# A change to a kernel

A Trainium2 kernel in raw Bass. Each change is traced through the code before it is run; then its result is given, and at the end why.

## The inputs

From the reference program:

~~~python
D_MODEL = 1024
BATCH = 1
SEQ = 512
DEPTH = 1
GRID_W = 64
CTX_LEN = 256
HEAD_DIM = 64
A_Q_HEADS = D_MODEL // (2 * HEAD_DIM)
A_KV_HEADS = A_Q_HEADS // 4
B_Q_HEADS = D_MODEL // (2 * HEAD_DIM)
B_KV_HEADS = B_Q_HEADS // 4
A_Q_DIM = A_Q_HEADS * HEAD_DIM
A_KV_DIM = A_KV_HEADS * HEAD_DIM
B_Q_DIM = B_Q_HEADS * HEAD_DIM
B_KV_DIM = B_KV_HEADS * HEAD_DIM
PROJ_SIZES = (A_Q_DIM, A_KV_DIM, A_KV_DIM, B_Q_DIM, B_KV_DIM, B_KV_DIM)
IN_DIM = A_Q_DIM + 2 * A_KV_DIM + B_Q_DIM + 2 * B_KV_DIM
MIX_DIM = A_Q_DIM + B_Q_DIM
WINDOW = 128
BLOCK = 128
ROPE_THETA = 10000.0
N_GROUPS = 4
EXPERTS_PER_GROUP = 8
N_EXPERTS = N_GROUPS * EXPERTS_PER_GROUP
TOP_K_IN_GROUP = 2
EXPERT_FF = D_MODEL // 2
EPS = 1e-6
NEG_INF = -1e30
kernel_name = 'hymba_style_dual_attention_hier_moe_dit'
_drawn_inputs = setup_inputs
def setup_inputs(seed: int = 0) -> dict:
    key = jax.random.key(seed)
    ks = jax.random.split(key, 24)
    L, D = DEPTH, D_MODEL
    def normal(k, shape, scale):
        return jax.random.normal(k, shape, dtype=jnp.float32) * scale
    def gain(k, shape):
        return 1.0 + normal(k, shape, 0.02)
    return {
        'x': normal(ks[0], (BATCH, SEQ, D), 1.0),
        'c': normal(ks[1], (BATCH, D), 1.0),
        'ctx': normal(ks[2], (BATCH, CTX_LEN, D), 1.0),
        'c_ctx': normal(ks[3], (D,), 1.0),
        'w_mod': normal(ks[4], (L, D, 6 * D), 0.5 * D ** -0.5),
        'b_mod': normal(ks[5], (L, 6 * D), 0.02),
        'attn_pre_norm': gain(ks[6], (L, D)),
        'attn_post_norm': gain(ks[7], (L, D)),
        'w_in': normal(ks[8], (L, D, IN_DIM), D ** -0.5),
        'a_sink': normal(ks[9], (L, A_Q_HEADS), 0.5),
        'b_q_norm': gain(ks[10], (L, HEAD_DIM)),
        'b_k_norm': gain(ks[11], (L, HEAD_DIM)),
        'a_out_norm': gain(ks[12], (L, A_Q_DIM)),
        'b_out_norm': gain(ks[13], (L, B_Q_DIM)),
        'w_out': normal(ks[14], (L, MIX_DIM, D), MIX_DIM ** -0.5),
        'ffn_pre_norm': gain(ks[15], (L, D)),
        'ffn_post_norm': gain(ks[16], (L, D)),
        'w_group': normal(ks[17], (L, D, N_GROUPS), D ** -0.5),
        'b_group': normal(ks[18], (L, N_GROUPS), 0.01),
        'w_router': normal(ks[19], (L, D, N_EXPERTS), D ** -0.5),
        'b_router': normal(ks[20], (L, N_EXPERTS), 0.01),
        'w_gate': normal(ks[21], (L, N_EXPERTS, D, EXPERT_FF), D ** -0.5),
        'w_up': normal(ks[22], (L, N_EXPERTS, D, EXPERT_FF), D ** -0.5),
        'w_down': normal(ks[23], (L, N_EXPERTS, EXPERT_FF, D), EXPERT_FF ** -0.5),
    }
def setup_inputs(seed=0):
    import zlib
    import numpy as np
    out = dict(_drawn_inputs(seed))
    spreads = {}
    factors = {'attn_pre_norm': 3.969,
     'attn_post_norm': 3.997,
     'a_sink': 8.0,
     'b_q_norm': 8.0,
     'b_k_norm': 8.0,
     'a_out_norm': 3.803,
     'b_out_norm': 4.438,
     'ffn_post_norm': 8.0,
     'b_router': 4.312}
    for name, (base, spread) in spreads.items():
        noise = np.random.default_rng([zlib.crc32(name.encode()), seed]).standard_normal(out[name].shape)
        drawn = base * np.exp(spread * noise) if base else spread * noise
        out[name] = jnp.asarray(drawn.astype(out[name].dtype))
    for name, factor in factors.items():
        out[name] = (out[name] * factor).astype(out[name].dtype)
    return out
~~~

## The kernel

This version passes the check below. Parts that the changes do not touch are left out, as marked.

~~~python
import numpy as np
import concourse.bass as bass
from concourse import mybir
from contextlib import ExitStack
F32 = mybir.dt.float32
F32R = mybir.dt.float32r
BF16 = mybir.dt.bfloat16
I32 = mybir.dt.int32
ALU = mybir.AluOpType
ACT = mybir.ActivationFunctionType
AX = mybir.AxisListType
P = 128
D = 1024
SEQ, CTX = 512, 256
NT, NC = SEQ // P, CTX // P
KEYS = SEQ + CTX
NKB = KEYS // P
KD = D // P
IN_DIM = 1536
HD = 64
# ... lines 21 to 28 left out
CHUNK = 512
NMOD = 6 * D // CHUNK
# ... lines 31 to 33 left out
SCALE = HD ** -0.5
# ... lines 35 to 38 left out
for _name, _width in (("ident", P), ("cos", NT * HD), ("sin", NT * HD), ("selb", P), ("sel2", 2),
# ... lines 40 to 44 left out
def shape_constants():
# ... lines 46 to 50 left out
    axis = HD // 2
    inv = (THETA ** (-np.arange(0, axis, 2, dtype=np.float32) / axis)).astype(np.float32)
    tok = np.arange(SEQ)
    ang = np.concatenate([(tok // GRID_W).astype(np.float32)[:, None] * inv,
                          (tok % GRID_W).astype(np.float32)[:, None] * inv], axis=1)
    cos = np.repeat(np.cos(ang), 2, axis=1).reshape(NT, P, HD)
    sin = np.repeat(np.sin(ang), 2, axis=1).reshape(NT, P, HD)
# ... lines 58 to 60 left out
    put("selb", np.repeat((np.arange(P) % 32 == 0)[:, None], P, axis=1))
    put("sel2", np.stack([np.arange(P) % 32 == 0, np.arange(P) % 32 == 1], axis=1))
# ... lines 63 to 69 left out
def backbone_layer(nc, x, c, ctx_tok, c_ctx, w_mod, b_mod, attn_pre, attn_post, w_in, a_sink, bq_norm, bk_norm,
                   a_out, b_out, w_out, ffn_pre, ffn_post, w_group, b_group, w_router, b_router,
                   w_gate, w_up, w_down, cst_dram, out):
    KB = 1024
# ... lines 74 to 76 left out
    def at(name, shape, dt, off):
        return nc.alloc_sbuf_tensor_at(name, shape, dt, offset=BASE + off)
# ... lines 79 to 85 left out
    mslot = [at(f"mslot{j}", [P, KD, CHUNK], F32, 16 * KB * j) for j in range(4)]
    Q = at("Q", [P, HEADS, SEQ], F32R, 32 * KB)
    junk_in = at("junk_in", [P, D], F32, 144 * KB)
    V = at("V", [P, NKB, KVH * HD], F32, 64 * KB)
    pn = at("pn", [P, IN_DIM], F32, 70 * KB)
    QS = at("QS", [P, HEADS, 2 * HD], F32R, 76 * KB)
    rope_tmp = at("rope_tmp", [P, 2, 10, HD], F32, 76 * KB)
    KS = at("KS", [P, KVH, 2, 2 * HD], F32R, 84 * KB)
    gains = at("gains", [P, 10, HD], F32, 88 * KB)
    bmod = at("bmod", [NMOD, CHUNK], F32, 88 * KB + 2560)
    modrow = at("modrow", [P, CHUNK], F32, 88 * KB + 2560 + 2048)
    spad = at("spad", [P, KD, 32], F32, 88 * KB + 2560 + 4096)
    PT = [at(f"PT{j}", [P, 2, NKB, SEQ], F32, o * KB) for j, o in enumerate((70, 0))]
    mix_tmp = at("mix_tmp", [P, D], F32, 64 * KB)
    rest_tmp = at("rest_tmp", [P, D], F32, 68 * KB)
    junk = at("junk", [P, D], F32, 72 * KB)
    grp_junk = at("grp_junk", [P, 512], F32, 166 * KB)
    end_junk = at("end_junk", [P, D], F32, 120 * KB)
    mixg = at("mixg", [P, D], F32, 16 * KB)
    mixA = at("mixA", [P, D], F32, 76 * KB)
    oT = [at(f"oT{g}", [P, KD // 2, SEQ], F32, o * KB) for g, o in enumerate((24, 40))]
    win = at("win", [P, KD, IN_DIM], F32, 96 * KB)
    wout = at("wout", [P, KD, D], F32, 96 * KB)
    onat = at("onat", [P, NT, D], F32, 128 * KB)
    h2T = at("h2T", [P, KD, SEQ], F32, 128 * KB)
    hT = at("hT", [P, KD, KEYS], F32, 144 * KB)
# ... lines 112 to 119 left out
    xT = at("xT", [P, KD, P], F32, 112 * KB)
# ... lines 121 to 170 left out
    wr = keep("wr", [P, KD, NG + NE], F32)
# ... lines 172 to 175 left out
    modcol = keep("modcol", [P, 4, 2, KD], F32)
# ... lines 177 to 180 left out
    bss = keep("bss", [P, 10], F32)
# ... lines 182 to 194 left out
    with ctx:
        PS = ctx.enter_context(nc.psum_tensor("PS", [P, 8, CHUNK], F32))
        def sem(name):
            return ctx.enter_context(nc.semaphore(name))
        (x_in, stage_in, cst_in, small_in, rowgain_in, w_out_in, x_again, outs) = map(sem, (
            "x_in", "stage_in", "cst_in", "small_in", "rowgain_in", "w_out_in", "x_again", "outs"))
        wmod_in = [sem(f"wmod_in{j}") for j in range(4)]
        w_in_in = [sem(f"w_in_in{n}") for n in range(3)]
        slot_full = [sem(f"slot_full{j}_{h}") for j in range(6) for h in range(2)]
        slot_used = [sem(f"slot_used{j}_{h}") for j in range(6) for h in range(2)]
        (act_own, dve_own, pool_own, bf_ready, spad_zero, cols_done, spad_ready, ncol_ready, in_sq, in_rstd, xn_ready,
         mod_done, modrow_ready, modx_done, modx_taken, xt_done, hTx_ready, hTc_ready, qkv_done,
         pn_ready, bsq_ready, brstd_ready, roped, high_ready, heads_ready, stk_t) = map(sem, (
            "act_own", "dve_own", "pool_own", "bf_ready", "spad_zero", "cols_done", "spad_ready", "ncol_ready",
            "in_sq", "in_rstd", "xn_ready", "mod_done", "modrow_ready", "modx_done", "modx_taken",
            "xt_done", "hTx_ready", "hTc_ready", "qkv_done", "pn_ready", "bsq_ready", "brstd_ready",
            "roped", "high_ready", "heads_ready", "stk_t"))
        stk_evac = [sem("stk_evac_act"), sem("stk_evac_dve")]
# ... lines 213 to 228 left out
        end_ready = [sem("end_first_ready"), sem("end_second_ready")]
        final_added, y_half, bmod_in, sum_ready, ta_ready, ctx_in, xtx_out, xtc_out = map(sem, (
            "final_added", "y_half", "bmod_in", "sum_ready", "ta_ready", "ctx_in", "xtx_out", "xtc_out"))
        last_split, last_scat, row_done, row_taken, mixg_ready, x1_ready = map(sem, (
            "last_split", "last_scat", "row_done", "row_taken", "mixg_ready", "x1_ready"))
        block = ctx.enter_context(nc.Block())
        GROUPS = {ti: (range(6) if ti < NT else range(4, 6)) for ti in range(NT + NC)}
        TURN = [0, 1, NT, 2, 3, NT + 1]
        LAST_TURN = len(TURN) - 1
        MODS = {1: 4, 3: 6, 4: 8}
        BANKS = [3 if ti < NT else 2 for ti in TURN]
        STK = {}
        for ti in TURN:
            for g in GROUPS[ti]:
                STK[ti, g] = len(STK)
        def stk_count(upto, parity):
            return (upto + 1 - parity) // 2
        UNITS = [(pr, qt, hh) for pr in range(8) for qt in range(NT) for hh in range(2)]
        def window(pr, qt):
            return (max(0, qt - 1), min(NT - 1, qt + 1)) if pr < 4 else (0, NT - 1)
        def score_span(pr, qt):
            lo, hi = window(pr, qt)
            n = (hi - lo + 1) * P
# ... lines 252 to 254 left out
        def heads_evac(ti, parity, eng, copy):
            for g in GROUPS[ti]:
                n = STK[ti, g]
                if n % 2 != parity:
                    continue
                eng.wait_ge(stk_t, n + 1)
                src = PS[:, 3 * (TURN.index(ti) % 2) + g % 3, :]
                cols = slice(ti * P, (ti + 1) * P)
                if g < 4:
                    copy(Q[:, 4 * g:4 * g + 4, cols], src.rearrange("p (h t) -> p h t", h=4)).then_inc(stk_evac[parity], 1)
                else:
                    v = 2 * (g - 4)
                    copy(K[:, v:v + 2, :, cols],
                         src.rearrange("p (v o t) -> p v o t", v=2, o=2)).then_inc(stk_evac[parity], 1)
# ... lines 269 to 274 left out
        def _(sp):
# ... lines 276 to 290 left out
            for n in range(3):
                sp.dma_start(win[:, :, n * 512:(n + 1) * 512],
                             w_in[0][:, n * 512:(n + 1) * 512].rearrange("(k p) n -> p k n", p=P)
                             ).then_inc(w_in_in[n], 16)
            for i in range(4, NMOD):
# ... lines 296 to 312 left out
            sp.wait_ge(qkv_done, 3 * NT + 2 * NC)
# ... lines 314 to 344 left out
        def _(pe):
            mm, tr = nc.tensor.matmul, nc.tensor.transpose
# ... lines 347 to 349 left out
            def mod_chunk(i):
                pe.wait_ge(wmod_in[mod_slot(i)], 16 if i < 4 else 16 * ((i - 4) // 2 + 2))
                if i:
                    pe.wait_ge(modrow_ready, i)
                for kk in range(2):
                    for g in range(4):
                        mm(PS[32 * g:32 * g + 32, 6, :], spad[:, 2 * g + kk, :], mslot[mod_slot(i)][:, 2 * g + kk, :],
                           start=(kk == 0), stop=(kk == 1 and g > 0))
                mm(PS[0:32, 6, :], ident[0:NMOD, i:i + 1].to_broadcast([NMOD, 32]), bmod[:, :],
                   start=False, stop=True).then_inc(mod_done, 1)
            def mod_spread(i):
                pe.wait_ge(modrow_ready, i + 1)
                if i:
                    pe.wait_ge(modx_taken, i)
                else:
                    pe.wait_ge(ncol_ready, 1)
                if i // 2 in (2, 5):
                    last = mm(PS[:, 7, :], k_("selb"), modrow[:, :], start=True, stop=True)
                else:
                    for b in range(4):
                        last = mm(PS[:, 7, 2 * b:2 * b + 2], modrow[:, b * P:(b + 1) * P], k_("sel2"),
                                  start=True, stop=True)
                last.then_inc(modx_done, 1)
# ... lines 373 to 384 left out
            for i in (0, 1):
                mod_chunk(i)
                mod_spread(i)
            pe.wait_ge(xn_ready, NT + NC)
            x_transposes(range(0, KD // 2))
            mod_chunk(2)
            x_transposes(range(KD // 2, KD))
            mod_spread(2)
            mod_chunk(3)
# ... lines 394 to 428 stand in the diff
                        pe.wait_ge(stk_evac[(n - 3) % 2], (n - 3) // 2 + 1)
                    for q in range(4):
# ... lines 431 to 436 stand in the diff
                    last = mm(PS[:, 5, 0:NG + NE], modcol[:, 2, 0, k:k + 1].to_broadcast([P, P]), wr[:, k, :],
                              start=(k == 0), stop=(k == KD - 1))
                last.then_inc(row_done, 1)
            for t in range(NT + NC):
                project(t)
                if t == LAST_TURN:
# ... lines 443 to 449 stand in the diff
            mod_spread(NMOD - 1)
            pe.wait_ge(row_taken, 1)
            head_transposes(LAST_TURN)
            pe.wait_ge(stk_evac[0], stk_count(len(STK), 0))
            pe.wait_ge(stk_evac[1], stk_count(len(STK), 1))
            pe.wait_ge(modx_taken, NMOD)
            pe.wait_ge(bf_ready, 1)
            def scores(u):
                pr, qt, hh = UNITS[u]
                if u >= 2:
                    pe.wait_ge(p_ready, u - 1)
                kv, h = kv_head(pr), 2 * pr + hh
                lo, hi = window(pr, qt)
# ... lines 463 to 466 left out
                if end <= CHUNK:
                    o = S[:, 0:end].rearrange("p (a n) -> p a n", a=2)
                    a = lo * P // CTX
                    keys = lambda part: K[:, kv, part, :].rearrange("p (c n) -> p c n", n=CTX)[:, a::2 - a, :]
                else:
                    o = S[:, off:CHUNK]
                    keys = lambda part: K[:, kv, part, lo * P:(hi + 1) * P]
                mm(o, q, keys(0), start=True, stop=False)
                last = mm(o, q, keys(1), start=False, stop=not masks)
                for m, jb in masks:
                    at_ = off + (jb - lo) * P
                    last = mm(S[:, at_:at_ + P], identb[:, :], maskw[:, m, :], start=False, stop=(m, jb) == masks[-1])
                if end > CHUNK:
                    mm(S[:, CHUNK:end], q, K[:, kv, 0, SEQ:], start=True, stop=False)
                    last = mm(S[:, CHUNK:end], q, K[:, kv, 1, SEQ:], start=False, stop=True)
                last.then_inc(sc_done, 1)
            def prob_transposes(u):
                pr, qt, hh = UNITS[u]
                lo, hi = window(pr, qt)
                pe.wait_ge(p_ready, u + 1)
                if u:
                    pe.wait_ge(ptl_ready, u)
                    pe.wait_ge(ptc_ready, u)
                off, end = score_span(pr, qt)
                for n in range(hi - lo + 1):
                    tr(PS[:, 4, n * P:(n + 1) * P], Pb[:, u % 4, off + n * P:off + (n + 1) * P], ident)
                for n in range(2):
                    last = tr(PS[:, 5, n * P:(n + 1) * P], Pb[:, u % 4, end - CTX + n * P:end - CTX + (n + 1) * P], ident)
                last.then_inc(pt_done, 1)
            def values(pr, n):
# ... lines 497 to 504 left out
                for hh in range(2):
                    last = mm(PS[64 * hh:64 * hh + 64, 6, q0:q1], V[:, kb, kv * HD:(kv + 1) * HD],
# ... lines 507 to 518 left out
                for qt in range(NT):
                    last = tr(PS[:, 7, qt * P:(qt + 1) * P], onat[:, qt, pr * P:(pr + 1) * P], ident)
                last.then_inc(ont_done, 1)
            scores(0)
            scores(1)
            for u, (pr, qt, hh) in enumerate(UNITS):
                if pr >= 4:
# ... lines 526 to 535 stand in the diff
                    o_transposes(pr - 1)
            for n in range(NKB):
                values(7, n)
            o_again(6)
            def out_project(ti, g, halves=(0, 1)):
                for n in halves:
                    if ti and n == 0:
# ... lines 543 to 545 left out
                    for k in range(KD // 2):
                        last = mm(PS[:, 4 + 2 * g + n, :], oT[g][:, k, ti * P:(ti + 1) * P],
                                  wout[:, 4 * g + k, n * 512:(n + 1) * 512], start=(k == 0), stop=(k == KD // 2 - 1))
                    if n:
                        last.then_inc(proj_done[g], 1)
            def h2_transposes(ti):
# ... lines 552 to 555 left out
                for k in range(KD):
                    last = tr(PS[:, k // 4, (k % 4) * P:(k % 4 + 1) * P], x1[:, ti, k * P:(k + 1) * P], ident)
                last.then_inc(h2t_done, 1)
            def logits(ti):
# ... lines 560 to 562 left out
                for k in range(KD):
                    last = mm(PS[:, 2, ti * w:(ti + 1) * w], h2T[:, k, ti * P:(ti + 1) * P], wr[:, k, :],
                              start=(k == 0), stop=(k == KD - 1))
# ... lines 566 to 585 left out
            for ti in range(NT):
                for tj in range(ti + 1):
                    mm(PS[:, 3, ti * NE:(ti + 1) * NE], beforeb[:, :] if tj == ti else onesb[:, :],
                       maskb[:, tj, :], start=(tj == 0), stop=(tj == ti))
            for tj in range(NT):
                last = mm(PS[:, 3, NT * NE:(NT + 1) * NE], onesb[:, :], maskb[:, tj, :], start=(tj == 0), stop=(tj == NT - 1))
            last.then_inc(pos_done, 1)
            SCAT_BANKS = (6, 7, 5)
            def gather(n, ks=range(KD)):
                if 0 in ks:
                    pe.wait_ge(M_ready, n + 1)
                for k in ks:
                    for part in range(3):
                        for ti in range(NT):
                            last = mm(PS[:, k // 4, (k % 4) * P:(k % 4 + 1) * P],
# ... lines 601 to 605 left out
            def scatter(s, bank, done):
# ... lines 607 to 609 left out
                mm(o, lhs, yH[:, half], start=True, stop=False)
                mm(o, lhs, yL[:, half], start=False, stop=True).then_inc(done, 1)
            def product(m, it, between=None):
                for k in range(KD):
# ... lines 614 to 618 left out
                    for e in range(2):
                        last = mm(PS[CAP * e:CAP * (e + 1), 3 + m, :], xT[:, k, CAP * e:CAP * (e + 1)],
                                  slot[j][:, e, k % 4, :], start=(k == 0), stop=(k == KD - 1))
# ... lines 622 to 625 left out
            def expert_pair(it, more=True):
# ... lines 627 to 651 left out
                if more:
                    gather(it + 1, range(6, KD))
                pe.wait_ge(hidT_ready, it + 1)
                for f in range(KF):
                    pe.wait_ge(slot_full[8 + f], 16 * it + 16)
                    for n in range(2):
                        for e in range(2):
                            last = mm(PS[CAP * e:CAP * (e + 1), 6 + n, :], hidT[:, f, CAP * e:CAP * (e + 1)],
# ... lines 660 to 680 left out
        def _(act):
# ... lines 682 to 692 left out
            act.dma_start(gains[:, 0, :], spread(bq_norm[0], [P, HD])).then_inc(small_in, 16)
            act.dma_start(gains[:, 8, :], spread(bk_norm[0], [P, HD])).then_inc(small_in, 16)
# ... lines 695 to 700 left out
            def mod_row(i):
                act.wait_ge(mod_done, i + 1)
                if i:
                    act.wait_ge(modx_done, i)
                fn(modrow[:, :], PS[:, 6, :], ACT.Copy).then_inc(modrow_ready, 1)
            mod_row(0)
# ... lines 707 to 716 left out
            def ctx_out(ks):
                for k in ks:
                    act.wait_ge(xt_done, k + 1)
                    fn(hT[:, k, SEQ:], PS[:, 2 * (k % 3) + 1, 0:CTX], ACT.Copy).then_inc(xtc_out, 1)
            mod_row(1)
            ctx_out(range(0, KD // 2))
            mod_row(2)
            ctx_out(range(KD // 2, KD))
            mod_row(3)
            act.wait_ge(modx_taken, 4)
            act.wait_ge(xtc_out, KD)
            for k in range(KD):
                fn(hT[:, k, SEQ:], hT[:, k, SEQ:], ACT.Identity,
                   bias=modcol[:, 0, 1, k:k + 1], scale=modcol[:, 1, 1, k:k + 1]).then_inc(hTc_ready, 1)
            def heads_out(t):
                ti = TURN[t]
                if t:
                    act.wait_ge(heads_ready, 2 * t)
# ... lines 735 to 740 stand in the diff
                    else:
                        fn(pn[:, 512 + 768 * n:768 + 768 * n], PS[:, b + n, 0:256], ACT.Copy).then_inc(pn_ready, 1)
                    if t in MODS and n < 2:
                        mod_row(MODS[t] + n)
# ... lines 745 to 751 stand in the diff
                    mod_row(NMOD - 1)
                act.wait_ge(roped, t + 1)
                if ti < NT:
                    fn(QS[:, :, 0:HD].rearrange("p (g h) d -> p g h d", g=2),
                       pg[:, :, 0:512].rearrange("p g (h d) -> p g h d", d=HD), ACT.Copy)
                for g in range(2):
                    src = pg[:, g, 512:640].rearrange("p (v o d) -> p v o d", v=2, o=1).to_broadcast([P, 2, 2, HD])
                    last = fn(KS[:, 2 * g:2 * g + 2, 0, :].rearrange("p v (o d) -> p v o d", o=2), src, ACT.Copy)
                last.then_inc(high_ready, 1)
            act_copy = lambda o, i: fn(o, i, ACT.Copy)
            for t in range(NT + NC):
                heads_out(t)
            heads_evac(TURN[LAST_TURN], 0, act, act_copy)
            def context_probs(u):
                pr, qt, hh = UNITS[u]
                act.wait_ge(pt_done, u + 1)
                if pr >= 2:
                    act.wait_ge(av_done, pr - 1)
                fn(PT[pr % 2][:, hh, 4:6, qt * P:(qt + 1) * P], PS[:, 5, 0:CTX].rearrange("p (b t) -> p b t", b=2),
                   ACT.Copy).then_inc(ptc_ready, 1)
# ... lines 772 to 789 left out
            for u, (pr, qt, hh) in enumerate(UNITS):
                off, end = score_span(pr, qt)
                if u and pr >= 4:
                    context_probs(u - 1)
                act.wait_ge(nm_ready, u + 1)
                if u >= 4:
                    act.wait_ge(pt_done, u - 3)
# ... lines 797 to 807 stand in the diff
                    oT_out(pr - 2)
                if 44 <= u < 44 + NT:
                    group_squares(0, [u - 44])
            context_probs(len(UNITS) - 1)
            oT_out(6)
            o_copy(7)
            def mix_a(ti):
# ... lines 815 to 854 left out
            def xT_upper(n):
                act.wait_ge(gx_done, n * 2 + 2)
                for k in range(4, KD):
# ... lines 858 to 860 left out
            def expert_pair(it, more=True):
# ... lines 862 to 867 left out
                for n, done in enumerate((y_half, slot_used[11])):
                    act.wait_ge(done, it + 1)
# ... lines 870 to 889 left out
        def _(dve):
            V_ = nc.vector
            tt, ts, cp = V_.tensor_tensor, V_.tensor_scalar, V_.tensor_copy
            own = [0]
            def then(ins):
                own[0] += 1
                ins.then_inc(dve_own, 1)
                dve.wait_ge(dve_own, own[0])
# ... lines 898 to 903 left out
            V_.memset(onesb[:, :], 1.0).then_inc(bf_ready, 1)
            dve.wait_ge(spad_ready, 2)
            cp(ncol[:, :], PS[:, 7, 16:40]).then_inc(ncol_ready, 1)
            def mod_take(i):
                dve.wait_ge(modx_done, i + 1)
                part, half = i // 2, i % 2
                if part in (2, 5):
                    g = (g1p if part == 2 else g2p)[:, half * CHUNK:(half + 1) * CHUNK]
                    dve.wait_ge(rowgain_in, 32)
                    tt(g, PS[:, 7, :], g, ALU.mult).then_inc(modx_taken, 1)
                    return
                which = {0: 0, 1: 1, 3: 2, 4: 3}[part]
                for who in range(2):
                    src = PS[:, 7, 0:8].rearrange("p (b w) -> p b w", w=2)[:, :, who]
                    dst = modcol[:, which, who, 4 * half:4 * half + 4]
                    if which % 2 == 0:
                        last = cp(dst, src)
                    else:
                        base = 8 * (which // 2) + 4 * half
                        last = V_.scalar_tensor_tensor(out=dst, in0=src, scalar=1.0, in1=ncol[:, base:base + 4],
                                                       op0=ALU.add, op1=ALU.mult)
                last.then_inc(modx_taken, 1)
            dve.wait_ge(ncol_ready, 1)
            mod_take(0)
            dve.wait_ge(in_rstd, 1)
            for ti in range(NT):
                ts(xin[:, ti, :], xin[:, ti, :], rstd[:, S_IN + ti:S_IN + ti + 1], None, ALU.mult).then_inc(xn_ready, 1)
            mod_take(1)
            for k in range(KD):
                dve.wait_ge(xt_done, k + 1)
                cp(hT[:, k, 0:SEQ], PS[:, 2 * (k % 3), :]).then_inc(xtx_out, 1)
            dve.wait_ge(xtx_out, KD)
            for i in (2, 3):
                mod_take(i)
                dve.wait_ge(modx_taken, i + 1)
                for k in range(4 * (i - 2), 4 * (i - 1)):
                    ts(hT[:, k, 0:SEQ], hT[:, k, 0:SEQ], modcol[:, 1, 0, k:k + 1], modcol[:, 0, 0, k:k + 1],
                       ALU.mult, ALU.add).then_inc(hTx_ready, 1)
            dve.wait_ge(small_in, SMALL)
            then(ts(neg_sink[:, :], sink[:, :], -1.0, None, ALU.mult))
            cp(gains[:, 1:8, :], gains[:, 0:1, :].to_broadcast([P, 7, HD]))
            then(cp(gains[:, 9, :], gains[:, 8, :]))
            def heads(t):
                ti = TURN[t]
                latent = ti < NT
                dve.wait_ge(pn_ready, sum(BANKS[:t + 1]))
                if t:
                    dve.wait_ge(stk_t, STK[TURN[t - 1], 5] + 1)
                n0 = 0 if latent else 8
                nb = 10 - n0
                bh = pn[:, 768 + 64 * n0:768 + 640].rearrange("p (h d) -> p h d", d=HD)
                tmp = rope_tmp[:, 0, n0:10, :]
                then(tt(tmp, bh, bh, ALU.mult))
                V_.tensor_reduce(out=bss[:, n0:10], in_=tmp, axis=AX.X, op=ALU.add).then_inc(bsq_ready, 1)
                dve.wait_ge(brstd_ready, t + 1)
                then(tt(bh, bh, brs[:, n0:10].rearrange("p (h o) -> p h o", o=1).to_broadcast([P, nb, HD]), ALU.mult))
                last = tt(bh, bh, gains[:, n0:10, :], ALU.mult)
                pg = pn[:, :].rearrange("p (g s) -> p g s", g=2)
                if latent:
                    then(last)
                    qk = pg[:, :, 0:640].rearrange("p g (h d) -> p g h d", d=HD)
                    qk2 = pg[:, :, 0:640].rearrange("p g (h i w) -> p g h i w", i=HD // 2, w=2)
                    tm2 = rope_tmp[:, :, :, :].rearrange("p g h (i w) -> p g h i w", w=2)
                    a = CST["sin"][0] + ti * HD
                    sn = cst[:, a:a + HD].rearrange("p (o q i w) -> p o q i w", o=1, q=1, w=2)
                    a = CST["cos"][0] + ti * HD
                    cs = cst[:, a:a + HD].rearrange("p (o q d) -> p o q d", o=1, q=1).to_broadcast([P, 2, 10, HD])
                    for w in range(2):
                        last = tt(tm2[:, :, :, :, w], qk2[:, :, :, :, 1 - w],
                                  sn[:, :, :, :, w].to_broadcast([P, 2, 10, HD // 2]), ALU.mult)
                    then(last)
                    then(tt(qk, qk, cs, ALU.mult))
                    last = tt(qk, qk, rope_tmp[:, :, :, :], ALU.add)
                last.then_inc(roped, 1)
                dve.wait_ge(high_ready, t + 1)
                if latent:
                    for g in range(2):
                        tt(QS[:, 8 * g:8 * g + 8, HD:], pg[:, g, 0:512].rearrange("p (h d) -> p h d", d=HD),
                           QS[:, 8 * g:8 * g + 8, 0:HD].bitcast(F32), ALU.subtract)
                for g in range(2):
                    src = pg[:, g, 512:640].rearrange("p (v o d) -> p v o d", v=2, o=1).to_broadcast([P, 2, 2, HD])
                    last = tt(KS[:, 2 * g:2 * g + 2, 1, :].rearrange("p v (o d) -> p v o d", o=2), src,
                              KS[:, 2 * g:2 * g + 2, 0, :].rearrange("p v (o d) -> p v o d", o=2).bitcast(F32),
                              ALU.subtract)
                last.then_inc(heads_ready, 1)
            for t in range(NT + NC):
                heads(t)
                if t + 1 in MODS:
                    mod_take(MODS[t + 1])
                    mod_take(MODS[t + 1] + 1)
                if t == LAST_TURN - 1:
                    mod_take(NMOD - 2)
                    dve.wait_ge(row_done, 1)
                    tt(rbias[:, :], PS[:, 5, 0:NG + NE], rbias[:, :], ALU.add).then_inc(row_taken, 1)
                heads_evac(TURN[t], 1, dve, cp)
            mod_take(NMOD - 1)
            def latent_probs(u):
                pr, qt, hh = UNITS[u]
                lo, hi = window(pr, qt)
                nb = hi - lo + 1
                dve.wait_ge(pt_done, u + 1)
                if pr >= 2:
                    dve.wait_ge(av_done, pr - 1)
                cp(PT[pr % 2][:, hh, lo:hi + 1, qt * P:(qt + 1) * P],
                   PS[:, 4, 0:nb * P].rearrange("p (b t) -> p b t", b=nb)).then_inc(ptl_ready, 1)
            def o_natural(pr):
# ... lines 1010 to 1012 left out
                if pr < 4:
                    dve.wait_ge(sink_ready, 8 * (pr + 1))
                    then(tt(den, rsp, esn[:, 8 * pr:8 * pr + 8], ALU.add))
                    rsp = den
                then(V_.reciprocal(den, rsp))
                dve.wait_ge(ot_done, pr + 1)
                r = den.rearrange("p (q h o) -> p q h o", h=2, o=1).to_broadcast([P, NT, 2, HD])
                tt(onat[:, :, pr * P:(pr + 1) * P].rearrange("p q (h d) -> p q h d", h=2),
                   PS[:, 7, :].rearrange("p (q h d) -> p q h d", q=NT, h=2), r, ALU.mult).then_inc(onat_ready, 1)
            dve.wait_ge(qkv_done, 3 * NT + 2 * NC)
            for u, (pr, qt, hh) in enumerate(UNITS):
# ... lines 1024 to 1026 left out
                then(V_.tensor_reduce(out=mx[:, u % 2:u % 2 + 1], in_=S[:, off:end], axis=AX.X, op=ALU.max))
# ... lines 1028 to 1031 left out
                if pr < 4:
                    h = 2 * pr + hh
                    ts(nm[:, u % 8:u % 8 + 1], mx[:, u % 2:u % 2 + 1], -SCALE, neg_sink[:, h:h + 1],
                       ALU.mult, ALU.min).then_inc(nm_ready, 1)
                else:
                    ts(nm[:, u % 8:u % 8 + 1], mx[:, u % 2:u % 2 + 1], -SCALE, None, ALU.mult).then_inc(nm_ready, 1)
                if u:
                    latent_probs(u - 1)
                if u == 6:
                    for k in range(KD):
                        ts(wr[:, k, :], wr[:, k, :], modcol[:, 3, 0, k:k + 1], None, ALU.mult)
# ... lines 1043 to 1050 left out
            def low_part(ti):
                dve.wait_ge(mid_cut, ti + 1)
                tt(xparts[:, 2, ti, :], rest_tmp[:, :], xparts[:, 1, ti, :], ALU.subtract).then_inc(parts_ready, 1)
            dve.wait_ge(grp_rstd, 2)
            dve.wait_ge(x_again, 16)
            for ti in range(NT):
# ... lines 1057 to 1062 left out
                V_.scalar_tensor_tensor(out=mix_tmp[:, :], in0=PS[:, 6:8, :].rearrange("p b n -> p (b n)"),
                                        scalar=rstd[:, n:n + 1], in1=mixA[:, :], op0=ALU.mult, op1=ALU.add
# ... lines 1065 to 1068 left out
                tt(mixg[:, :], mix_tmp[:, :], g1p[:, :], ALU.mult).then_inc(mixg_ready, 1)
# ... lines 1070 to 1073 left out
                V_.scalar_tensor_tensor(out=x1[:, ti, :], in0=mixg[:, :],
                                        scalar=rstd[:, S_MIX + ti:S_MIX + ti + 1], in1=x1[:, ti, :],
                                        op0=ALU.mult, op1=ALU.add).then_inc(x1_ready, 1)
# ... lines 1077 to 1081 left out
                tt(rest_tmp[:, :], xn2[:, ti % 2, :], xparts[:, 0, ti, :], ALU.subtract).then_inc(rest_ready, 1)
# ... lines 1083 to 1087 left out
            for ti in range(NT):
                last = V_.scalar_tensor_tensor(out=lg[:, ti, :], in0=PS[:, 2, ti * w:(ti + 1) * w],
                                               scalar=rstd[:, S_FFN + ti:S_FFN + ti + 1], in1=rbias[:, :],
                                               op0=ALU.mult, op1=ALU.add)
            then(last)
            def col(v, n):
                return v[:, :].rearrange("p (t o) -> p t o", o=1).to_broadcast([P, NT, n])
            def first_max(one_hot, top, values, n):
                tmp = one_hot
                rev = k_("rev")[:, EPG - n:EPG].rearrange("p (o n) -> p o n", o=1).to_broadcast([P, NT, n])
                then(V_.tensor_reduce(out=top[:, :], in_=values, axis=AX.X, op=ALU.max))
                then(tt(tmp[:, :, :], values, col(top, n), ALU.is_equal))
                then(tt(tmp[:, :, :], tmp[:, :, :], rev, ALU.mult))
                then(V_.tensor_reduce(out=mt_[:, :], in_=tmp[:, :, :], axis=AX.X, op=ALU.max))
                then(tt(one_hot[:, :, :], tmp[:, :, :], col(mt_, n), ALU.is_equal))
            gl = lg[:, :, 0:NG]
            first_max(ohg, gmax, gl, NG)
            tt(g1t[:, :, :], gl, col(gmax, NG), ALU.subtract).then_inc(gdiff, 1)
            el = lg[:, :, NG:].rearrange("p t (g e) -> p t g e", g=NG)
            then(tt(picked[:, :, :, :], el,
                    ohg[:, :, :].rearrange("p t (g o) -> p t g o", o=1).to_broadcast([P, NT, NG, EPG]), ALU.mult))
            then(V_.tensor_reduce(out=es[:, :, :], in_=picked[:, :, :, :].rearrange("p t g e -> p t e g"),
                                  axis=AX.X, op=ALU.add))
            first_max(oh1, m1, es[:, :, :], EPG)
            then(V_.scalar_tensor_tensor(out=e1t[:, :, :], in0=oh1[:, :, :], scalar=NEG, in1=es[:, :, :],
                                         op0=ALU.mult, op1=ALU.add))
            first_max(oh2, m2, e1t[:, :, :], EPG)
            tt(mt_[:, :], m2[:, :], m1[:, :], ALU.subtract).then_inc(d21_ready, 1)
            then(tt(mke[:, :, :], oh1[:, :, :], oh2[:, :, :], ALU.add))
# ... lines 1117 to 1119 left out
            tt(maskb[:, :, :].rearrange("p t (g e) -> p t g e", g=NG), gsel, by_group(mke), ALU.mult).then_inc(mask_ready, 1)
            tt(maskf[:, :, :].rearrange("p t (g e) -> p t g e", g=NG), gsel, by_group(mke), ALU.mult)
            V_.memset(cw[:, :, NE:], 0.0)
            then(V_.memset(slotval[:, :, NE:], -1.0))
            dve.wait_ge(pos_done, 1)
            then(V_.scalar_tensor_tensor(out=slotval[:, :, 0:NE],
                                         in0=PS[:, 3, 0:NT * NE].rearrange("p (t n) -> p t n", t=NT), scalar=1.0,
                                         in1=maskf[:, :, :], op0=ALU.add, op1=ALU.mult))
            ts(slotval[:, :, 0:NE], slotval[:, :, 0:NE], -1.0, None, ALU.add).then_inc(shifted, 1)
            def expert_weights():
                dve.wait_ge(gexp_ready, 1)
                then(V_.tensor_reduce(out=gsum[:, :], in_=gexp[:, :, :], axis=AX.X, op=ALU.add))
                then(V_.reciprocal(gw[:, :], gsum[:, :]))
                dve.wait_ge(e21_ready, 1)
                then(ts(w2t[:, :], e21[:, :], 1.0, None, ALU.add))
                then(V_.reciprocal(w1t[:, :], w2t[:, :]))
                then(tt(w1t[:, :], w1t[:, :], gw[:, :], ALU.mult))
                then(tt(w2t[:, :], w1t[:, :], e21[:, :], ALU.mult))
# ... lines 1138 to 1143 left out
            def match(pair):
                sv = slotval[:, :, bass.ds(pair * 2, 2)].rearrange("p t (e o) -> p t e o", o=1).to_broadcast([P, NT, 2, CAP])
                io = k_("iota").rearrange("p (o q c) -> p o q c", o=1, q=1).to_broadcast([P, NT, 2, CAP])
                tt(M[:, :, :, :], io, sv, ALU.is_equal).then_inc(M_ready, 1)
            def weigh(pair, n):
                dve.wait_ge(M_ready, n + 1)
                cv = cw[:, :, bass.ds(pair * 2, 2)].rearrange("p t (e o) -> p t e o", o=1).to_broadcast([P, NT, 2, CAP])
                tt(MW[:, :, :, :], M[:, :, :, :], cv, ALU.mult).then_inc(MW_ready, 1)
# ... lines 1152 to 1157 left out
            def expert_pair(pair, it, more=True):
# ... lines 1159 to 1162 left out
                for s in range(8):
                    dve.wait_ge(scat_done, it * 8 + (s + 1))
                    a = acc[:, s // 2, s % 2 * CHUNK:(s % 2 + 1) * CHUNK]
                    tt(a, PS[:, (6, 7, 5)[s % 3], :], a, ALU.add).then_inc(acc_added, 1)
                dve.wait_ge(mwt_done, it + 1)
                ts(MT[:, :], PS[:, 2, :], 0.0, None, ALU.not_equal)
                V_.tensor_reduce(out=wslot[:, :], in_=PS[:, 2, :], axis=AX.X, op=ALU.add).then_inc(mt_ready, 1)
# ... lines 1170 to 1172 left out
                V_.scalar_tensor_tensor(out=hid[:, :], in0=gate_act[:, :], scalar=wslot[:, :], in1=PS[:, 4, :],
                                        op0=ALU.mult, op1=ALU.mult).then_inc(hid_ready, 1)
# ... lines 1175 to 1198 left out
            with dve.If(fullest > CAP):
                with dve.Fori(1, ROUNDS) as r:
                    with dve.If(fullest > r * CAP):
                        dve.wait_ge(shifted, r)
                        ts(slotval[:, :, :], slotval[:, :, :], float(-CAP), None, ALU.add).then_inc(shifted, 1)
# ... lines 1204 to 1207 left out
            cp(bss[:, 1:2], bss[:, 1:2]).then_inc(last_split, 1)
            for ti in range(NT):
                dve.wait_ge(last_scat, 2 * (ti + 1))
                a = acc[:, ti, :]
                tt(a, PS[:, 2 * ti:2 * ti + 2, :].rearrange("p b n -> p (b n)"), a, ALU.add).then_inc(final_added, 1)
            for ti in range(NT):
                dve.wait_ge(end_rstd, ti + 1)
                a = acc[:, ti, :]
                V_.scalar_tensor_tensor(out=a, in0=a, scalar=rstd[:, S_END + ti:S_END + ti + 1], in1=g2p[:, :],
                                        op0=ALU.mult, op1=ALU.mult).then_inc(end_scaled, 1)
                dve.wait_ge(end_scaled, ti + 1)
                if ti >= NT // 2:
                    tt(a, a, x1[:, ti, :], ALU.add).then_inc(end_ready[1], 1)
        @block.gpsimd
        def _(pool):
# ... lines 1223 to 1226 left out
            def inverse_root(n, sums, means, roots, a, b, done):
                G.tensor_scalar(means[:, a:b], sums[:, a:b], 1.0 / n, EPS, ALU.mult, ALU.add).then_inc(pool_own, 1)
                own[0] += 1
                pool.wait_ge(pool_own, own[0])
                G.tensor_tensor(roots[:, a:b], means[:, a:b], k_("half")[:, 0:1].to_broadcast([P, b - a]),
                                ALU.pow).then_inc(done, 1)
            pool.wait_ge(in_sq, NT + NC)
            inverse_root(D, ss, ms, rstd, S_IN, S_IN + 6, in_rstd)
            for t, ti in enumerate(TURN):
                pool.wait_ge(bsq_ready, t + 1)
# ... lines 1237 to 1259 left out
            for ti in range(NT // 2):
                pool.wait_ge(end_scaled, ti + 1)
                G.tensor_tensor(acc[:, ti, :], acc[:, ti, :], x1[:, ti, :], ALU.add).then_inc(end_ready[0], 1)
# ... lines 1263 to 1280 left out
~~~

## The check

Each version is built for the chip and then run in the instruction-level simulator with its race detector on. The run must end, and the outputs must be finite and agree with the reference within bounds. A version can fail by a data race, a semaphore race, a deadlock, NaN or inf, wrong values, a read of memory that it has not written, or a refusal by the build. The simulator fills memory that was never written with NaN and refuses most reads of bytes that still belong to an earlier tile.

## Change 1, to the kernel above

~~~diff
--- before.py
+++ after.py
@@ -394,35 +394,10 @@
             mod_spread(3)
             pe.wait_ge(xtx_out, KD)
             pe.wait_ge(xtc_out, KD)
-            def project(t):
-                ti = TURN[t]
-                if t >= 2:
-                    done = STK[TURN[t - 2], 5] + 1
-                    pe.wait_ge(stk_evac[0], stk_count(done, 0))
-                    pe.wait_ge(stk_evac[1], stk_count(done, 1))
-                if ti == NT:
-                    pe.wait_ge(hTc_ready, KD)
-                b = 3 * (t % 2)
-                for n in range(BANKS[t]):
-                    if t == 0:
-                        pe.wait_ge(w_in_in[n], 16)
-                    o, lo, hi = ((PS[:, b + n, :], 512 * n, 512 * n + 512) if ti < NT
-                                 else (PS[:, b + n, 0:256], 512 + 768 * n, 768 + 768 * n))
-                    for k in range(KD):
-                        if t == 0 and n == 0:
-                            pe.wait_ge(hTx_ready, k + 1)
-                        last = mm(o, hT[:, k, ti * P:(ti + 1) * P], win[:, k, lo:hi], start=(k == 0), stop=(k == KD - 1))
-                    last.then_inc(qkv_done, 1)
-                    if t in MODS and n < 2:
-                        if n:
-                            mod_spread(MODS[t])
-                        mod_chunk(MODS[t] + n)
-                if t in MODS:
-                    mod_spread(MODS[t] + 1)
-            def head_transposes(t):
+            def head_transposes(t, groups=None):
                 ti = TURN[t]
                 pe.wait_ge(heads_ready, 2 * (t + 1))
-                for g in GROUPS[ti]:
+                for g in groups or GROUPS[ti]:
                     n = STK[ti, g]
                     b = 3 * (t % 2) + g % 3
                     if g >= 3 and ti < NT:
@@ -431,6 +406,34 @@
                         src = QS[:, 4 * g + q, :] if g < 4 else KS[:, 2 * (g - 4) + q // 2, q % 2, :]
                         last = tr(PS[:, b, q * P:(q + 1) * P], src.bitcast(F32), ident)
                     last.then_inc(stk_t, 1)
+            def project(t):
+                ti = TURN[t]
+                if ti == NT:
+                    pe.wait_ge(hTc_ready, KD)
+                b = 3 * (t % 2)
+                for n in range(BANKS[t]):
+                    if t == 0:
+                        pe.wait_ge(w_in_in[n], 16)
+                    if t >= 2 and (TURN[t - 2], 3 + n) in STK:
+                        done = STK[TURN[t - 2], 3 + n]
+                        pe.wait_ge(stk_evac[done % 2], done // 2 + 1)
+                    o, lo, hi = ((PS[:, b + n, :], 512 * n, 512 * n + 512) if ti < NT
+                                 else (PS[:, b + n, 0:256], 512 + 768 * n, 768 + 768 * n))
+                    for k in range(KD):
+                        if t == 0 and n == 0:
+                            pe.wait_ge(hTx_ready, k + 1)
+                        last = mm(o, hT[:, k, ti * P:(ti + 1) * P], win[:, k, lo:hi], start=(k == 0), stop=(k == KD - 1))
+                        if k == KD - 1:
+                            last.then_inc(qkv_done, 1)
+                        if t in MODS and n == 2 and k == 1:
+                            mod_spread(MODS[t] + 1)
+                        groups = GROUPS[TURN[t - 1]]
+                        if t and n == 2 and k >= 2 and k - 2 < len(groups):
+                            head_transposes(t - 1, [groups[k - 2]])
+                    if t in MODS and n < 2:
+                        if n:
+                            mod_spread(MODS[t])
+                        mod_chunk(MODS[t] + n)
             def router_row():
                 pe.wait_ge(small_in, SMALL)
                 for k in range(KD):
@@ -443,7 +446,7 @@
                     mod_spread(NMOD - 2)
                     mod_chunk(NMOD - 1)
                     router_row()
-                if t:
+                if t and BANKS[t] == 2:
                     head_transposes(t - 1)
                 if t == LAST_TURN - 1:
                     mod_chunk(NMOD - 2)
@@ -526,10 +529,10 @@
                     prob_transposes(u)
                 if u + 2 < len(UNITS):
                     scores(u + 2)
+                if pr < 4:
+                    prob_transposes(u)
                 if pr and 1 <= u % 8 <= 6:
                     values(pr - 1, u % 8 - 1)
-                if pr < 4:
-                    prob_transposes(u)
                 if pr >= 2 and u % 8 == 3:
                     o_again(pr - 2)
                 if pr and u % 8 == 7:
@@ -735,6 +738,8 @@
                 b = 3 * (t % 2)
                 done = sum(BANKS[:t])
                 for n in range(BANKS[t]):
+                    if t and n == 2:
+                        heads_evac(TURN[t - 1], 0, act, act_copy)
                     act.wait_ge(qkv_done, done + n + 1)
                     if ti < NT:
                         fn(pn[:, n * 512:(n + 1) * 512], PS[:, b + n, :], ACT.Copy).then_inc(pn_ready, 1)
@@ -745,7 +750,7 @@
                 act.wait_ge(pn_ready, done + BANKS[t])
                 pg = pn[:, :].rearrange("p (g s) -> p g s", g=2)
                 fn(V[:, ti, :].rearrange("p (g s) -> p g s", g=2), pg[:, :, 640:768], ACT.Copy).then_inc(heads_ready, 1)
-                if t:
+                if t and BANKS[t] == 2:
                     heads_evac(TURN[t - 1], 0, act, act_copy)
                 if t == LAST_TURN - 1:
                     mod_row(NMOD - 2)
@@ -797,11 +802,11 @@
                 S = PS[:, 2 * (u % 2):2 * (u % 2) + 2, :].rearrange("p b n -> p (b n)")
                 fn(Pb[:, u % 4, off:end], S[:, off:end], ACT.Exp, bias=nm[:, u % 8:u % 8 + 1], scale=SCALE,
                    accum_out=rs[:, u:u + 1]).then_inc(p_ready, 1)
+                if u and pr < 4:
+                    context_probs(u - 1)
                 if pr < 4:
                     h = 2 * pr + hh
                     fn(esn[:, u:u + 1], sink[:, h:h + 1], ACT.Exp, bias=nm[:, u % 8:u % 8 + 1]).then_inc(sink_ready, 1)
-                if u and pr < 4:
-                    context_probs(u - 1)
                 if u % 8 == 7 and pr:
                     o_copy(pr - 1)
                 if pr >= 2 and u % 8 == 4:
~~~

### Trace

1. Hunks in order.
 - PE, `project` and `head_transposes`: the wait for all evacuations of turn t-2 becomes one wait per bank. `head_transposes(t - 1, [group])` is issued inside the n == 2 matmuls, and `mod_spread(MODS[t] + 1)` moves to k == 1. Touches PS banks 0-5 and 7, `stk_t`, `stk_evac`, `modx_done`.
 - PE loop: a separate `head_transposes(t - 1)` stays only where BANKS is 2 (t = 2, 5).
 - PE units: `prob_transposes(u)` moves before `values` for pr < 4. Banks 4, 5, 6.
 - ACT `heads_out`: the even evacuation moves before the n == 2 copy of three-bank turns.
 - ACT later evacuation: only for BANKS 2.
 - ACT units: `context_probs(u - 1)` moves before the sink Exp.

2. Numbers. TURN = [0, 1, 4, 2, 3, 5] and BANKS = [3, 3, 2, 3, 3, 2]. STK: turn 0 has 0-5, turn 1 has 6-11, turn 2 (g 4, 5) has 12-13, turn 3 has 14-19, turn 4 has 20-25, turn 5 has 26-27. Even numbers are evacuated by ACT (`stk_evac[0]`), odd ones by DVE (`stk_evac[1]`). Transposes of turn t go to bank 3*(t%2) + g%3.

3. Are all groups still transposed once and in STK order? In project(1), n = 2, k = 2..7 gives groups 0..5 of turn 0. Project(3) gives g 4 and 5 of turn 2 at k = 2, 3. Project(4) gives six groups of turn 3. Turns 1 and 4 go through the loop at t = 2 and 5, and turn 5 through `head_transposes(LAST_TURN)`. `stk_t` stays in order, which `eng.wait_ge(stk_t, n + 1)` needs.

4. Could the interleaving deadlock? At t = 1 PE reaches k = 2 of n = 2 and waits `heads_ready` 2. That needs only ACT's V copy and DVE's heads(0). ACT, after copying n = 0 and 1 and doing mod_row(4) and mod_row(5), runs `heads_evac(TURN[0], 0, ...)` and waits stk_t 1, 3, 5. PE's g = 3 (STK 3) waits stk_evac[0] >= 1, which ACT gives after STK 0. Then g = 4 waits STK 1 from DVE, and g = 5 waits STK 2 from ACT.
 DVE reaches its evacuation after mod_take(4) and mod_take(5). The latter needs mod_spread(5), issued at k == 1, ahead of the transposes, and modrow_ready 6 comes from mod_row(5) before ACT's evacuation. No cycle. Turns 3 and 4 follow the same order with mods 6, 7 and 8, 9.

5. Is the bank 2 accumulation disturbed by the interleaving? Turn 4 accumulates in bank 2 while turn 3 transposes go to banks 3-5 and mod_spread goes to bank 7. `first_mm` clears only the bank it writes, so the partial sum in bank 2 keeps its bits. Turns 1 and 3 accumulate in bank 5 while transposes go to banks 0-2 (turn 1) or to banks 1 and 2 (turn 3). Separate banks throughout.

6. Do the per-bank waits cover the banks `project` writes? project(2): n = 0 waits STK 3 and n = 1 waits STK 4. project(3): 9, 10, 11. project(4): (4, 3) is not in STK, so bank 0 has no wait; its last reader was ACT's pn copy of turn 2, and PE already waited `heads_ready` 6 in head_transposes(2) inside project(3), which follows that copy. n = 1 and 2 wait STK 12 and 13. project(5): n = 0 waits STK 17 (stk_evac[1] >= 9) and n = 1 waits STK 18 (stk_evac[0] >= 10). These writes are covered.

7. A two-bank turn never waits for the third bank, which the old `stk_count(done, ...)` covered. Who writes it next? Turn 2: head_transposes(2) writes g 5 to bank 2 with no evacuation wait, since the guard asks `ti < NT`. STK 5 was read there by DVE in heads_evac(TURN[0], 1), before heads(1) and heads(2) on DVE. `heads_ready` 6 requires DVE's increment of heads(2), and the Trainium skill's PSUM page makes the VectorE queue strict FIFO. That chain orders bank 2.

8. Turn 5: the third bank is bank 5, holding STK 19 (turn 3, g 5), read in full by DVE's `copy(K[:, v:v + 2, :, cols], src...)`. The next writer is not a head transpose but `router_row`: `mm(PS[:, 5, 0:NG + NE], ...)`, issued after project(5), `mod_spread(NMOD - 2)` and `mod_chunk(NMOD - 1)`. Does anything make PE wait for stk_evac[1] >= 10? Before the change project(5) did: done = 20, stk_count(20, 1) = 10. Now the wait stops at 9, which is STK 17.

9. Indirect chains, each followed.
 - mod_spread(10) waits modx_taken 10, given by mod_take(9). DVE runs it after heads(3) and before `heads_evac(TURN[3], 1, dve, cp)`, so it precedes the read of STK 19.
 - It also waits modrow_ready 11, from ACT's mod_row(10) in heads_out(4). ACT's waits up to there are heads_ready 8 (DVE heads(3), earlier than the read), qkv_done and stk_t from PE, its own pn_ready, and mod_done and modx_done from PE. None comes after STK 19's copy.
 - stk_evac[0] >= 10 is ACT's STK 18, unrelated to DVE's 19.
 - mod_chunk(11) waits modrow_ready 11 and the weight DMA. The SP lines issuing that DMA are left out; nothing printed ties it to the evacuation.
 - router_row itself waits only `small_in`.
 - `heads_ready` 10, which would follow DVE's heads(4) and so the copy, is waited only in head_transposes(4), after router_row.
 So the DVE read of bank 5 and the PE write to columns 0:36 of the same bank have no order. On the chip the Trainium skill's PSUM page treats a TensorE write and a VectorE read of one bank and quadrant as needing a semaphore. In usual timing DVE has long finished, because STK 19 is transposed before mod_chunk(10) and project(5), but that is time, not order.

10. Later uses of bank 5: head_transposes(5) comes after `pe.wait_ge(row_taken, 1)`, with the DVE read of the row before it and the STK 19 copy earlier still on DVE. Closed for that write only.

11. Attention reorder. prob_transposes(u) waits p_ready u+1, ptl_ready u and ptc_ready u, none of them from `values` of the same unit. context_probs waits av_done pr-1, which concerns values(pr-2), finished at unit 8(pr-1)+6. The waits inside `values` are left out, but it now has more transposes ahead of it, not fewer.

12. ACT's sink Exp after context_probs(u-1): that waits pt_done u, and PE reaches prob_transposes(u-1) on p_ready u, already given. nm slot u%8 is rewritten by DVE at u+8, after latent_probs(u+6) waited pt_done u+7, hence p_ready u+7, which follows sink u on ACT. Ordered.

13. Weighing: no deadlock shows, and values in the simulated timing would likely be right. The lost wait for STK 19 leaves PE's router_row unordered against DVE's evacuation of bank 5. A race detector that checks order should report a data race in PSUM. The remaining doubt is a hidden ordering through the SP lines, or a detector that looks only at overlap in time.

Verdict before the run: it fails with a data race (chance of passing: 14 in 100).

### Result

The version failed with a data race.

~~~text
PsumBankConflict: PSUM bank conflict (core 0): PE WRITE(PS) and the earlier DVE READ(PS) both use PSUM bank 5, partitions 0-31, and nothing orders them: the earlier instruction is DVE instruction #99 and engine PE is only synchronized with DVE instructions through #98.
Prior Instruction I-4173 : DVE TensorCopy wait:S[stk_t]>=20 out=[dt.float32r@K_90_set+3328:[[6144, 128], [768, 4], [1, 128]]] in=[dt.float32@PS_set+2560:[[4096, 128], [1, 512]]]  update:S[stk_evac_dve]++1
Current Instruction I-919 :  PE Matmult wait:S[small_in]>=112 out=[dt.float32@PS_set+2560:[[4096, 128], [1, 36]]] in=[dt.float32@wr_138_set:[[288, 128], [1, 36]], dt.float32@modcol_143_set+32:[[64, 128], [0, 128]]] start_tensor_calc=True stop_tensor_calc=False tile_size=(128, 128) tile_position=(0, 0) 
~~~

## Trying a fix

Step 8 found it: `stk_t`>=20 marks DVE instruction #99 as the STK 19 copy from bank 5, and the 36-column Matmult is `router_row`. PE is synchronized only through #98. `router_row` must itself wait for `stk_evac[1]` 10, since `project` writes no third bank in turn 5.

~~~diff
--- before.py
+++ after.py
@@ -437,4 +437,6 @@
             def router_row():
                 pe.wait_ge(small_in, SMALL)
+                done = STK[TURN[LAST_TURN - 2], 5]
+                pe.wait_ge(stk_evac[done % 2], done // 2 + 1)
                 for k in range(KD):
                     last = mm(PS[:, 5, 0:NG + NE], modcol[:, 2, 0, k:k + 1].to_broadcast([P, P]), wr[:, k, :],
~~~

`STK[TURN[3], 5]` is 19, so PE waits `stk_evac[1]` >= 10, DVE's increment on the conflicting copy. That copy needs `stk_t` 20, which project(4) supplies, and mod_take(9), whose spread precedes those transposes; neither needs `router_row`, so no cycle appears. Turn 2's third bank stays ordered through `heads_ready` 6. The remaining risk is a later conflict in the reordered attention units, where some waits are left out; it seems small. Chance of passing: 90 in 100.

The patched version passed the check.

The pass confirms that the wait in `router_row` orders the STK 19 copy before the row's write, with no deadlock; the patched version was not run on a chip. It cures the fault and keeps all of the change's interleaving. One correction: "must itself wait" is too strong, since a wait for STK 19 in `project(5)` would also order the pair. The run does not prove the other hunks one by one.

## Why change 1 failed

The deciding rule is the Trainium skill's PSUM page: TensorE and VectorE need an order by semaphores, direct or through a chain, between accesses to one bank and quadrant. Before the change, `project(5)` supplied it by waiting for `stk_count(20, 1)`. A real overlap would raise `PSUM_COLLISION` or spoil `K`. Only the time taken by `mod_chunk(NMOD - 2)`, `project(5)`, `mod_spread(NMOD - 2)` and `mod_chunk(NMOD - 1)` separates the two on a chip; whether they ever meet is not run.

The trace in hindsight. Steps 8 and 9 decided it, and their conclusion holds: step 8 named the reader, the writer and the shrunken wait, and step 9 closed the other routes. One clause of step 9 is false as written: `heads_ready` 10 is not waited only in `head_transposes(4)`, since ACT waits for it too at the start of `heads_out(5)`. That opens no route, because PE waits for nothing that ACT does after that point until `router_row` is past.

The first result settles both doubts of step 13: the unprinted SP lines gave PE no order after the STK 19 copy, and the checker objects to missing order rather than to overlap. That run stopped at `router_row` and said nothing of the attention reorder. The patched version ran to the end and passed, which agrees with steps 4, 11 and 12 in the simulator.

To carry over. When one wait for a whole group of evacuations is split into a wait per bank, list every bank of the group, find the next writer of each, and check that a wait or a chain, such as `heads_ready` 6 for bank 2, still orders it after the evacuation. Check above all turns that use fewer banks than the turn whose evacuations they waited for, since a later writer such as `router_row` may have relied on the dropped wait.
